# A change to a kernel

A Trainium2 kernel in raw Bass. Each change is traced through the code before it is run; then its result is given, and at the end why.

## The inputs

From the reference program:

~~~python
D_MODEL = 1024
BATCH = 1
SEQ = 512
DEPTH = 2
N_MEM = 256
XA_HEADS = 4
XA_HD = D_MODEL // XA_HEADS
W_A = D_MODEL
H_A = 8
HD_A = W_A // H_A
CONV_A = 4
C_RG = 8.0
W_B = D_MODEL // 2
POOL_WINDOWS = (2, 4, 8, 16)
G_B = len(POOL_WINDOWS)
HD_B = W_B // G_B
IN_AB = 2 * W_A + W_B
OUT_AB = W_A + W_B
CONV_C = 31
D_FF = 3 * D_MODEL
CONV_F = 3
EPS = 1e-6
N_EVEN = (DEPTH + 1) // 2
N_ODD = DEPTH // 2
DEPTH_2 = 1
GRID_W = 64
HEAD_DIM = 64
RWKV_HEADS = 8
RWKV_WIDTH = RWKV_HEADS * HEAD_DIM
DECAY_RANK = 64
ICLR_RANK = 64
GATE_RANK = 128
NA_HEADS = 8
NA_WIDTH = NA_HEADS * HEAD_DIM
NA_MAX_WIN_ROWS = 8
NA_WIN_COLS = 16
N_GROUPS = 4
EXPERTS_PER_GROUP = 8
N_EXPERTS = N_GROUPS * EXPERTS_PER_GROUP
D_EXPERT = 256
TOP_K_IN_GROUP = 2
RMS_EPS = 1e-6
GN_EPS = 64e-5
NEG_INF = -1e30
RWKV_COLS = 3 * RWKV_WIDTH + 2 * DECAY_RANK + 2 * ICLR_RANK + GATE_RANK
NA_COLS = 3 * NA_WIDTH
GATE_COLS = 2 * D_MODEL
IN_COLS = RWKV_COLS + NA_COLS + GATE_COLS
def setup_inputs(seed=0):
    out = dict(first_inputs(seed))
    for name, value in second_inputs(seed + 1).items():
        if name != "x":
            out[name + "_2"] = value
    return out
def setup_inputs(seed=0):
    import zlib
    import numpy as np
    out = dict(_drawn_inputs(seed))
    spreads = {}
    factors = {'a_gate_x_b': 4.694,
     'a_gate_a_b': 8.0,
     'c_b_pw1': 3.386,
     'c_ln_b': 3.149,
     'xa_norm': 4.07,
     'xa_mem_norm': 2.908,
     'lnx_g_2': 2.937,
     'lnx_b_2': 6.447,
     'q_gain_2': 8.0,
     'k_gain_2': 8.0,
     'rpb_2': 7.654,
     'b_gate_2': 8.0,
     'b_router_group_2': 46.943,
     'b_router_expert_2': 3.135}
    for name, (base, spread) in spreads.items():
        noise = np.random.default_rng([zlib.crc32(name.encode()), seed]).standard_normal(out[name].shape)
        drawn = base * np.exp(spread * noise) if base else spread * noise
        out[name] = __import__('jax').numpy.asarray(drawn.astype(out[name].dtype))
    for name, factor in factors.items():
        out[name] = (out[name] * factor).astype(out[name].dtype)
    return out
~~~

## The kernel

This version passes the check below. Parts that the changes do not touch are left out, as marked.

~~~python
import itertools
import math
from contextlib import ExitStack
import numpy as np
import concourse.bass as bass
from concourse import mybir
F32 = mybir.dt.float32
F32R = mybir.dt.float32r
U8 = mybir.dt.uint8
U32 = mybir.dt.uint32
ALU = mybir.AluOpType
ACT = mybir.ActivationFunctionType
AX_X = mybir.AxisListType.X
P = 128
D = 1024
S = 512
KT = D // P
UNIT = 2048
N_MEM = 256
# ... lines 20 to 149 left out
    t, s = np.arange(P)[:, None] % CHUNK, np.arange(CHUNK)[None, :]
    masks = []
    for l in range(LEVELS):
        half = 1 << l
        block = (t // (2 * half) == s // (2 * half)) & (t // half > s // half)
        masks += [block, (t // (2 * half) == s // (2 * half)) & (t // half < s // half)]
    return np.ascontiguousarray(np.stack(masks, axis=1).astype(np.float32))
def _places(arrays):
    at, n = {}, 0
    for k, v in arrays.items():
        at[k] = (n, v.shape[1])
        n += v.shape[1]
    return at, n
class Line:
    counting = True
    def __init__(self, sem, step=1):
        self.sem, self.step, self.count, self.value = sem, step, 0, {}
    def mark(self, *event):
        self.count += self.step
        assert self.value.get(event, self.count) == self.count, event
        self.value[event] = self.count
        return self.sem, self.step
    def at(self, *event):
        return self.sem, (self.value.get(event, self.step) if Line.counting else self.value[event])
    def now(self):
        return self.sem, self.count
class Counting:
    def matmul(self, *args, **kw):
        return self
    transpose = activation = tensor_tensor = scalar_tensor_tensor = tensor_scalar = tensor_copy = matmul
    tensor_reduce = tensor_tensor_scan = copy_predicated = reciprocal = memset = tensor_tensor_reduce = matmul
    dma_start = indirect_dma_start = matmul
    def then_inc(self, *args):
        return self
    def wait_ge(self, *args):
        return self
def build(nc, stream, vectors, consts, rconsts, x_in, mem_in, gates_w, group_w, lora_w,
          router_b, bias_na, level_masks, expert_rows, econsts, conv_taps, out, x_spill, y_spill, p_spill, h_rows, y_rows):
    stack = ExitStack()
    lines = []
    def line(name, step=1):
        lines.append(Line(stack.enter_context(nc.semaphore(name)), step))
        return lines[-1]
    def dma_line(name):
        return line(name, 16)
    fill = itertools.count()
    def sb(ctx, name, shape, dt=F32):
        one = ctx.enter_context(nc.sbuf_tensor(name, shape, dt))
        over = math.prod(shape[1:]) * (1 if dt == U8 else 4) % 64
        if 0 < over <= 32:
            ctx.enter_context(nc.sbuf_tensor(f"fill{next(fill)}", [P, 8], F32))
        return one
    RAW, SLOTS = 2, 3
    x = sb(stack, "x", [P, KT, S])
    square = sb(stack, "square", [P, 2, S])
    rstd = sb(stack, "rstd", [P, S])
    both_gains = sb(stack, "both_gains", [P, KT])
    root = sb(stack, "root", [P, S])
    col, n_vec = _columns()
    vec = sb(stack, "vec_sb", [P, n_vec])
    c_at, n_const = _places(_consts())
    cst = sb(stack, "const_sb", [P, n_const])
    bank = [stack.enter_context(nc.psum_tensor(f"bank{i}", [P, S], F32)) for i in range(8)]
    def const(name):
        a, n = c_at[name]
        return cst[:, a:a + n]
    def vcol(name, i=0):
        return vec[:, col[name] + i:col[name] + i + 1]
    plan = _plan()
    n_units = len(plan)
    mixers_at = plan.index(("o_na", 0))
    place = {what: n for n, what in enumerate(plan)}
    def open_ring(ctx, tag):
        return {"xg": (sb(ctx, f"xg_hi{tag}", [P, KT, S], F32R), sb(ctx, f"xg_lo{tag}", [P, KT, S], F32R)),
                "raw": [sb(ctx, f"w_raw{i}{tag}", [P, UNIT]) for i in range(RAW)],
                "hi": [sb(ctx, f"w_hi{i}{tag}", [P, UNIT], F32R) for i in range(SLOTS)],
                "lo": [sb(ctx, f"w_lo{i}{tag}", [P, UNIT], F32R) for i in range(SLOTS)]}
    first_half = ExitStack()
    ring1 = open_ring(first_half, "")
    square_sum = sb(first_half, "square_sum", [P, S])
# ... lines 230 to 235 stand in the diff
        ab_y_hi, ab_y_lo = sb(ph, "ab_y_hi", [P, KT, S], F32R), sb(ph, "ab_y_lo", [P, KT, S], F32R)
        ab_xr = sb(ph, "ab_xr", [P, 2, S])
        ab_zr = sb(ph, "ab_zr", [P, 2, S])
        ab_gate = sb(ph, "ab_gate", [P, 4, S])
        ab_gated = sb(ph, "ab_gated", [P, 4, S])
        ab_ga = sb(ph, "ab_ga", [P, 4, S])
        ab_tmp = [sb(ph, f"ab_tmp{i}", [P, S]) for i in range(3)]
        ab_gw = sb(ph, "ab_gate_w", [P, 2, 2, P])
        ab_decay = sb(ph, "ab_decay", [P, 4 * KT])
        ab_pool_w = sb(ph, "ab_group_w", [P, 4, P])
    with ExitStack() as ph:
        m = {"o_hi": sb(ph, "xa0_o_hi", [P, KT, S], F32R), "o_lo": sb(ph, "xa0_o_lo", [P, KT, S], F32R),
             "m_hi": sb(ph, "xa0_m_hi", [P, KT, N_MEM], F32R), "m_lo": sb(ph, "xa0_m_lo", [P, KT, N_MEM], F32R),
             "k": sb(ph, "xa0_k", [P, 2, 2, N_MEM])}
        with ExitStack() as inner:
            m["square"] = sb(inner, "xa0_square", [P, 2, N_MEM])
            m["sum"] = sb(inner, "xa0_sum", [P, N_MEM])
        m["v"] = sb(ph, "xa0_v", [P, 2, 2, XA_HD])
        m["q"] = sb(ph, "xa0_q", [P, 2, 2, S])
        m["p"] = sb(ph, "xa0_p", [P, 2, 2, N_MEM])
        m["pT"] = sb(ph, "xa0_pT", [P, 2, S])
        m["stat"] = sb(ph, "xa0_stat", [P, 2, 8])
        xa = [m]
    with ExitStack() as ph:
        with ExitStack() as conv:
            c_mem = sb(conv, "c_mem", [P, KT, N_MEM])
            c_t1 = sb(conv, "c_t1", [P, 2, S])
            c_t2 = sb(conv, "c_t2", [P, 2, S])
            c_stack = sb(conv, "c_stack", [P, 4, S])
            c_w = sb(conv, "c_w", [P, 2, 4 * C_GROUPS, QUARTER])
            c_rows = sb(conv, "c_rows", [P, 4 * C_GROUPS * KT + QUARTER])
        with ExitStack() as inner:
            c_s_hi, c_s_lo = sb(inner, "c_s_hi", [P, KT, S], F32R), sb(inner, "c_s_lo", [P, KT, S], F32R)
        m = {"o_hi": sb(ph, "xa1_o_hi", [P, KT, S], F32R), "o_lo": sb(ph, "xa1_o_lo", [P, KT, S], F32R)}
        with ExitStack() as inner:
            c_h = sb(inner, "c_h", [P, KT, S])
        m["v"] = sb(ph, "xa1_v", [P, 2, 2, XA_HD])
        m["q"] = sb(ph, "xa1_q", [P, 2, 2, S])
        m["p"] = sb(ph, "xa1_p", [P, 2, 2, N_MEM])
        m["m_hi"], m["m_lo"] = (sb(ph, f"xa1_m_{part}", [P, KT, N_MEM], F32R) for part in ("hi", "lo"))
        m["k"] = sb(ph, "xa1_k", [P, XA_HEADS, 2, N_MEM])
        with ExitStack() as inner:
            c_mu, c_inv = sb(inner, "c_mu", [P, S]), sb(inner, "c_inv", [P, S])
        m["pT"] = sb(ph, "xa1_pT", [P, 2, S])
        m["stat"] = sb(ph, "xa1_stat", [P, 2, 8])
        xa.append(m)
    ffn = []
    for l in range(DEPTH):
        with ExitStack() as ph:
            with ExitStack() as inner:
                f_under_h = sb(inner, f"f{l}_under_h", [P, KT + 3, S])
            ffn.append({"hi": [sb(ph, f"f{l}_h_hi{i}", [P, KT, S], F32R) for i in range(2)],
                        "lo": [sb(ph, f"f{l}_h_lo{i}", [P, KT, S], F32R) for i in range(2)],
                        "z": sb(ph, f"f{l}_z", [P, 2, S]), "g": sb(ph, f"f{l}_g", [P, 2, S]),
                        "u": sb(ph, f"f{l}_u", [P, 2, S])})
    STAGES = 6
    PREP_STEPS, DIR_STEPS, TAIL_STEPS, NEXT_AT = 8, 22, 5, 16
    with ExitStack() as ph:
        p_stage = sb(ph, "p_stage", [P, STAGES, S])
        p_shift = sb(ph, "p_shift", [P, 2, S])
        p_mu0 = sb(ph, "p_mu0", [P, 15])
        p_rcol = sb(ph, "p_rstd_col", [P, 4])
        p_gain8 = sb(ph, "p_gain8", [P, 1])
    first_half.close()
    with ExitStack() as ph:
        rc_at, n_rc = _places(_rwkv_consts())
        rw = [{}, {}]
        def of_direction(d, *names):
            for m in names:
                shape = {"AR": [P, 3, S], "TB": [P, 16, HEAD], "MT2": [P, 2, 8, HEAD], "XT2": [P, 2, 8, HEAD],
                         "tokK": [P, 4, P], "GA": [P, 2, 4, P], "UW": [P, 2, 4, P], "DC": [P, 8]}.get(m, None)
                if m in ("B", "K", "Bh", "Kh"):
                    shape = [P, S]
                rw[d][m] = sb(ph, f"rw_{m}{d}", shape or [P, 8, HEAD])
        na_v = sb(ph, "na_v", [P, 2, 4, P])
        na_score = sb(ph, "na_score", [P, 4, S])
        na_pT = sb(ph, "na_pT", [P, 4, S])
        rw_tail = sb(ph, "rw_tail", [P, 2, S])
        na_bias = sb(ph, "na_bias", [P, 2, 10, GRID_W])
        na_out = sb(ph, "na_out", [P, S])
        na_stat = sb(ph, "na_stat", [P, 4, 64])
        for d in range(2):
            of_direction(d, "X", "LT")
        for d in range(2):
            of_direction(d, "GA")
        rw_rkv12 = []
        for part in range(2):
            for i in range(SLOTS):
                place_of = (i - mixers_at) % SLOTS, part
                if place_of in ((0, 0), (0, 1)):
                    rw_rkv12.append(sb(ph, f"rw_rkv{len(rw_rkv12) + 1}", [P, 3, S]))
                    of_direction(len(rw_rkv12) - 1, "U")
                else:
                    for names in {(1, 0): ("XT2",), (1, 1): ("UW",), (2, 0): ("MT2",), (2, 1): ("N", "S")}[place_of]:
                        for d in range(2):
                            of_direction(d, names)
        for d in range(2):
            of_direction(d, "TB", "tokK")
        for d in range(2):
            of_direction(d, "Lrk")
        rw_gap = sb(ph, "rw_gap", [P, 264])
        for d in range(2):
            of_direction(d, "B", "K", "Bh", "Kh")
        for d in range(2):
            of_direction(d, "AR")
        rw_key = sb(ph, "rw_key", [P, 2, S])
        rw_kk = sb(ph, "rw_kk", [P, S])
        rw_ksum = sb(ph, "rw_ksum", [P, 2, S])
        rw_tokV2 = sb(ph, "rw_tok_V", [P, 2, 4, P])
        rw_up = sb(ph, "rw_lora_w", [P, 3, RW])
        rw_rkv0 = sb(ph, "rw_rkv0", [P, 3, S])
        rw_c = sb(ph, "rw_constants", [P, n_rc])
        rw_masks = sb(ph, "rw_level_masks", [P, 2 * LEVELS, HEAD], U8)
        na_qk = sb(ph, "na_qk", [P, 2, S])
        rw_half = sb(ph, "rw_half", [P, 24])
        for d in range(2):
            of_direction(d, "DC")
    second_half = ExitStack()
    ring2 = open_ring(second_half, "_2")
    with ExitStack() as ph:
        mix_y_hi, mix_y_lo = sb(ph, "mix_y_hi", [P, 4, S], F32R), sb(ph, "mix_y_lo", [P, 4, S], F32R)
        mix_gate = sb(ph, "mix_gate", [P, 4, S])
        mix_y = sb(ph, "mix_y", [P, 3, S])
        mix_z_hi, mix_z_lo = sb(ph, "mix_z_hi", [P, KT, S], F32R), sb(ph, "mix_z_lo", [P, KT, S], F32R)
    second_half.close()
    with ExitStack() as ph:
        e_over_ring = sb(ph, "e_over_ring", [P, 4 + RAW + 2 * SLOTS, UNIT])
        e_rcol = sb(ph, "e_rstd_col", [P, 4])
        e_rb = sb(ph, "e_router_b", [P, 36])
        ec_at, n_ec = _places(_expert_consts())
        e_c = sb(ph, "e_constants", [P, n_ec])
        e_h_row = sb(ph, "e_h_row", [P, ROWS_AHEAD, D])
# ... lines 368 to 638 left out
        if i is not None and i not in (6, 8):
# ... lines 640 to 767 left out
        A.activation(decay_e, decay_s, ACT.Exp, scale=-1.0).then_inc(*act_ab.mark("decay_exp"))
# ... lines 769 to 1037 left out
    def sp_memory(Y, u):
        for k in (2 * u, 2 * u + 1):
            if k >= 2:
                Y.wait_ge(*act_xa.at(0, "mem_square", k - 2))
                Y.wait_ge(*dve_xa.at(0, "m_lo", k - 2))
            Y.dma_start(xa_mem[:, k % 2, :], mem_in[:, k, :]).then_inc(*mem_load[k % 2].mark(k))
    def act_memory(A, u):
        m = xa[0]
        for k in (2 * u, 2 * u + 1):
            A.wait_ge(*dve_ab.at("y_lo", KT - 1))
            A.wait_ge(*mem_load[k % 2].at(k))
            A.activation(m["m_hi"][:, k, :], xa_mem[:, k % 2, :], ACT.Identity,
                         scale=vcol("xa_mem_norm0", k)).then_inc(*act_xa.mark(0, "m_hi", k))
# ... lines 1051 to 1054 left out
    def dve_memory(V, u):
        m = xa[0]
        for k in (2 * u, 2 * u + 1):
            V.wait_ge(*act_xa.at(0, "m_hi", k))
            stt(V, m["m_lo"][:, k, :], xa_mem[:, k % 2, :], vcol("xa_mem_norm0", k),
                m["m_hi"][:, k, :].bitcast(F32), ALU.mult, ALU.subtract).then_inc(*dve_xa.mark(0, "m_lo", k))
# ... lines 1061 to 1074 left out
    def pe_keys(T, l, *tiles):
        for j in tiles:
            b = take_bank(T, (l, "k", j), dve_xa, l, "k", j)
            project(T, place[(f"wk{l}", j // 2)], 2 * P, j % 2, (xa[l]["m_hi"], xa[l]["m_lo"]), range(KT), b, pe_xa,
                    (l, "k", j), (lambda k: dve_xa.at(l, "m_lo", k)) if j == 0 else None, width=N_MEM)
    def dve_keys(V, l, *tiles):
        for j in tiles:
# ... lines 1082 to 1084 left out
            V.tensor_tensor(keys_of(l, j), held(l, "k", j)[:, 0:N_MEM], xa_m_rstd[:, :], ALU.mult).then_inc(
                *dve_xa.mark(l, "k", j))
    def pe_xa_begin(T):
        b = take_bank(T, ("mem_sum",), act_xa, "m_root")
        T.wait_ge(*pool_xa.at("mem_sum", KT - 1))
        matmul(T, b[:, 0:N_MEM], const("ones"), xa[0]["sum"][:, :]).then_inc(*pe_xa.mark("mem_sum"))
        pe_keys(T, 0, 0, 1)
    def act_xa_begin(A):
        act_take(A, place[("wk0", 0)])
        A.wait_ge(*pe_xa.at("mem_sum"))
        A.activation(xa_m_rstd[:, :], held("mem_sum")[:, 0:N_MEM], ACT.Sqrt, scale=1.0 / D,
# ... lines 1096 to 1110 left out
    def pe_xa_stage(T, l):
# ... lines 1112 to 1118 left out
        def values(u):
# ... lines 1120 to 1122 left out
            for t in range(2):
                b = take_bank(T, (l, "v", u, t), dve_xa, l, "v", u, t)
                rows = slice(t * P, (t + 1) * P)
                for k in range(KT):
                    mm = split_matmul(T, b[:, 0:2 * P], m["m_hi"][:, k, rows], m["m_lo"][:, k, rows],
# ... lines 1128 to 1137 left out
        def open_out(j):
# ... lines 1139 to 1142 left out
            for k in range(KT - 2):
                T.wait_ge(*dve_xa.at(l, "o_lo", k))
                split_matmul(T, b[:, :], hi[:, k, j * P:(j + 1) * P], lo[:, k, j * P:(j + 1) * P],
                             m["o_hi"][:, k, :], m["o_lo"][:, k, :], k == 0, False)
# ... lines 1147 to 1149 left out
        for h in range(XA_HEADS):
# ... lines 1151 to 1153 left out
            for pair in range(2):
                for u in range(2):
                    qt = 2 * pair + u
                    for c in range(2):
                        mm = matmul(T, b_s[pair][:, u * N_MEM:(u + 1) * N_MEM],
# ... lines 1159 to 1183 left out
            for c in range(2):
                j = 2 * h + c
                b = take_bank(T, (l, "o", j), dve_xa, l, "o_lo", j)
# ... lines 1187 to 1189 left out
        pe_out(T, units_of(f"wo{l}", 4), 2 * P, (m["o_hi"], m["o_lo"]), range(KT), pe_xa, (l, "x"), i + 1,
               ready=lambda k: dve_xa.at(l, "o_lo", k), opened=opened)
    def act_xa_stage(A, l):
# ... lines 1193 to 1196 left out
        for h in range(XA_HEADS):
# ... lines 1198 to 1216 left out
            for c in range(2):
                j = 2 * h + c
                A.wait_ge(*pe_xa.at(l, "o", j))
                A.activation(m["o_hi"][:, j, :], held(l, "o", j)[:, :], ACT.Copy).then_inc(*act_xa.mark(l, "o_hi", j))
        act_out(A, units_of(f"wo{l}", 4), 2 * P, dve_xa, (l, "x"), i + 1, pe_xa.at(l, "q", 3, 1), None)
    def dve_xa_stage(V, l):
# ... lines 1223 to 1240 left out
        for h in range(XA_HEADS):
# ... lines 1242 to 1274 left out
            for c in range(2):
                j = 2 * h + c
                V.wait_ge(*act_xa.at(l, "o_hi", j))
                V.tensor_tensor(m["o_lo"][:, j, :], held(l, "o", j)[:, :], m["o_hi"][:, j, :].bitcast(F32),
                                ALU.subtract).then_inc(*dve_xa.mark(l, "o_lo", j))
# ... lines 1280 to 1415 left out
    def act_conformer(A):
# ... lines 1417 to 1419 left out
        for k in range(KT):
            A.activation(xa[1]["m_hi"][:, k, :], c_mem[:, k, :], ACT.Identity,
                         scale=vcol("xa_mem_norm1", k)).then_inc(*act_xa.mark(1, "m_hi", k))
# ... lines 1423 to 1459 left out
    def dve_conformer(V):
# ... lines 1461 to 1480 left out
        def pointwise(j):
            i = j % 2
            dve_take(V, place[("pw1", j)])
            if j == 0:
                for k in range(KT):
                    V.wait_ge(*act_xa.at(1, "m_hi", k))
                    stt(V, xa[1]["m_lo"][:, k, :], c_mem[:, k, :], vcol("xa_mem_norm1", k),
                        xa[1]["m_hi"][:, k, :].bitcast(F32), ALU.mult, ALU.subtract).then_inc(
                        *dve_xa.mark(1, "m_lo", k))
# ... lines 1490 to 1827 left out
        of = rw_masks[:, 2 * l + which, :].rearrange("p (b e c) -> p b e c", e=2, c=1 << l)[:, :, which, :]
# ... lines 1829 to 2524 left out
                V.tensor_tensor(St[:, c_next, :], held("S", t, d, step)[:, 0:HEAD], N_[:, c, :], ALU.add).then_inc(
                    *done.mark("S", t, step))
# ... lines 2527 to 3374 left out
~~~

## The check

Each version is built for the chip and then run in the instruction-level simulator with its race detector on. The run must end, and the outputs must be finite and agree with the reference within bounds. A version can fail by a data race, a semaphore race, a deadlock, NaN or inf, wrong values, a read of memory that it has not written, or a refusal by the build. The simulator fills memory that was never written with NaN and refuses most reads of bytes that still belong to an earlier tile.

## Change 1, to the kernel above

~~~diff
--- before.py
+++ after.py
@@ -230,6 +230,7 @@
     xa_mem = sb(first_half, "xa_mem", [P, 2, N_MEM])
     xa_m_rstd = sb(first_half, "xa_m_rstd", [P, N_MEM])
     xa_m_col = sb(first_half, "xa_m_rstd_col", [P, 2])
+    sb(first_half, "beside_columns", [P, 16])
     with ExitStack() as ph:
         with ExitStack() as inner:
             ab_under_y = sb(inner, "ab_under_y", [P, 2, KT, S])
~~~

### Trace

1. The diff has one hunk. It adds `sb(first_half, "beside_columns", [P, 16])` after `xa_m_col`. The result is unused. It touches SBUF placement only: no bank, semaphore, loop index or instruction changes.

2. Size of the new tile. `math.prod([16]) * 4` is 64 bytes per partition and `64 % 64 = 0`, so no fill tile follows. Everything opened later while `first_half` is open moves up by 64 bytes. That covers the `ab_`, `xa0_`, `xa1_`, `c_`, `f0/f1` and `p_` tiles. `ring1`, `square_sum`, `xa_mem`, `xa_m_rstd` and `xa_m_col` come earlier and stay.

3. Does the new tile need a writer? Nothing names it, so no operand reads it, and no engine rule applies to it.

4. Do the first-half phases move against each other? Each `with ExitStack() as ph` starts on the same base, now 64 higher for all, so their overlaps are unchanged. The tiles after `first_half.close()` return to the old base and do not move, so only overlaps between the two families change.

5. First-half bytes, counted from `xg_hi`. The two xg tiles take 2*16384 = 32768. Raw adds 16384, giving 49152. Hi adds 24576, giving 73728, and lo gives 98304. `square_sum` ends at 100352, `xa_mem` at 102400, `xa_m_rstd` at 103424. `xa_m_col` is 8 bytes with a fill; taking the fill rule as completing 64, it ends at 103488. Before the change `p_stage` is 103488..115776 (6*2048) and `p_shift` is 115776..119872. After it they are 103552..115840 and 115840..119936.

6. Second-half bytes on the same base. `na_v` 4096, `na_score` 8192, `na_pT` 8192, `rw_tail` 4096, `na_bias` 5120, `na_out` 2048 and `na_stat` 1024 sum to 32768, the xg end. X, LT and GA for both directions end at 49152, the raw end. The six slot-sized groups of 8192 end at 98304. `TB` and `tokK`, (4096+2048)*2, end at 110592. `Lrk` ends at 114688. `rw_gap` is 264*4 = 1056, and `1056 % 64 = 32` brings a fill of 32, so it ends at 115776.

7. The first `of_direction(d, "B", "K", "Bh", "Kh")` therefore puts `rw_B0` at 115776..117824. Before the change this is exactly where `p_stage` ends: the gap brings B to the byte after the stage. Afterwards `p_stage` reaches 115840, so the last 64 bytes of stage slot 5, columns 496..511, share bytes with columns 0..15 of `rw_B0`. `rw_Bh0` begins at 119872, so its first 64 bytes are newly under the end of `p_shift`; it already lay over `p_mu0` and its neighbours.

8. Can `rw_B0` be live while slot 5 is? `RWKV_COLS` is 1920, 15 tiles of 128; `NA_COLS` is 12 tiles and `GATE_COLS` 16. If each tile takes one stage slot in turn, slot 5 holds tiles 5, 11, 17, 23, 29, 35 and 41, mostly after the RWKV columns are finished. `p_shift` and the 15 columns of `p_mu0` fit work on those first 15 tiles only, so a wait covering `p_shift` need not cover a late slot 5.

9. The layout points to early preparation. `rw_rkv0`, `AR`, `B`, `K`, `rw_key`, `rw_kk`, `rw_ksum` and `rw_up` all lie beyond both the ring and the stage, while `rw_rkv1/2`, `TB`, `tokK` and `Lrk` lie under them. That split suits a first RWKV pass running while the projection still uses the stage. A stage slot presumably drains to `p_spill` by DMA, and the Trainium skill says a DMA's data is settled only when its full semaphore increment has arrived. The lines that write `rw_B0` and their waits are left out, so a wait on slot 5's store can be neither shown nor excluded.

10. Space. The tallest summable first-half phase, xa1, is 77888 bytes from the shifted base and grows by 64. The widths of `vec_sb`, `const_sb`, `c_w` and `rw_constants` are left out, so the total cannot be formed. A growth of 64 bytes is small.

11. `ring2`, the `mix_` tiles and the `e_` tiles do not move. The first-half tiles beneath them belong to stages that end well earlier.

12. Weighing. The strongest finding is the new 64-byte overlap of `p_stage` slot 5 with `rw_B0`, at a border that `rw_gap` brings out exact to the byte. The forecast is an unordered access between a late stage write or its store and the first write of `rw_B0`. A pass remains possible if an unseen wait already drains the stage before B is written.

Verdict before the run: it fails with a data race (chance of passing: 27 in 100).

### Result

The version failed with a data race.

~~~text
RaceCondition: Single-core race (core 0)
WRITE(rw_B0) without proper synchronization with prior op READ(p_stage) that updates p_store5 to 96, but this WRITE only waited on p_store5 >= 80. The prior op is SDMA packets on HWDGE queue of SP (qSPDynamicHW) engines 0,1,2,3,4,5,6,7,8,9,10,11,12,13,14,15 (#354 on engine 0).
Prior Instruction I-23433 :  SP DMACopy wait:S[act_second]>=41 out=[dt.float32@p_spill_set+1769472:[[512, 128], [1, 512]]] in=[dt.float32@p_stage_set+2560:[[3072, 128], [1, 512]]] queue=qSPDynamicHW mode=Copy oob_is_err=True cce_op=AluOpType.bypass single_packet=False ant_dge_precooked=True  update:S[p_store5]+=16
Current Instruction I-16925 : ACT Activation out=[dt.float32@rw_B0_set:[[512, 128], [1, 512]]] in=[dt.float32@x_set+2057:[[4096, 128], [65, 8], [1, 64]], 0, 0.6065306597126334, 0] func=ActivationFunctionType.Exp  update:S[act_rwkv0]++1
~~~

## Trying a fix

Steps 7 and 12 already found this: the read of p_stage at 2560, slot 5, and the write of rw_B0 share 64 bytes. Its store brings p_store5 to 96; the write waited for 80. rw_gap must grow by those 64 bytes, restoring the border without touching left-out waits.

~~~diff
--- before.py
+++ after.py
@@ -335,5 +335,5 @@
         for d in range(2):
             of_direction(d, "Lrk")
-        rw_gap = sb(ph, "rw_gap", [P, 264])
+        rw_gap = sb(ph, "rw_gap", [P, 280])
         for d in range(2):
             of_direction(d, "B", "K", "Bh", "Kh")
~~~

280 columns are 1120 bytes, and 1120 % 64 is still 32, so the fill stays and rw_B0 starts at 115840, where p_stage now ends. Every later rw_ tile moves with the p_ tiles and keeps its place against them. The mix_ borders fall in the same rw_ tiles as before. The risk is space: the second-half peak grows by 64 bytes, and its total rests on left-out widths. A changed border with the small e_ tiles is less likely. Chance of passing: 85 in 100.

The patched version passed the check.

The run confirms that padding `rw_gap` by 64 bytes clears the race and that the space suffices; the patched version was not run on a chip. The patch cures the fault: the two tiles share no bytes again, no order is added and the new tile stays. It gives up 64 bytes in the second-half layout. The overlap of `p_shift` with `rw_Bh0` goes too, and no other place needs mending.

## Why change 1 failed

The deciding rule, that an engine's write races with an unordered earlier DMA read of shared bytes, comes from the message. The Trainium skill adds that engines run independently and a DMA is finished only at its full increment. In the passing kernel the same instructions are protected by placement alone: the stage ends exactly where `rw_B0` begins. A chip could spill `Exp` results in place of stage columns; not run.

The trace in hindsight. Steps 5 to 7 decided it: their recounted border agrees with the buffers and slot in the message. One detail of step 9 is false and changes nothing: not all of `TB` lies under the ring and the stage, since `rw_TB0`, at 98304..102400, lies between them, under `square_sum` and `xa_mem`. Steps 8 and 9 rested on an assumed slot order and an unseen wait. The result settles the doubt that mattered: the write of `rw_B0` has no order against the sixth store out of slot 5, since it waits only for the fifth. That store goes to `p_spill_set+1769472`, block 27 of 65536 elements, so the assumed tile order stays unproved. Step 11 also leaned on left-out code. The second overlap in step 7, `p_shift` against `rw_Bh0`, is not reported; the patched version lacks it, because `rw_Bh0` now starts at 119936, where `p_shift` ends.

To carry over. When a tile is added to a stack that later closes, compute the byte borders between the tiles it shifts and the unshifted tiles that reuse the space, then look for a wait across each new overlap.
